# A change to a kernel

A Trainium2 kernel in Tile for eight cores. Each change is traced through the code before it is run; then its result is given, and at the end why.

## The inputs

From the reference program:

~~~python
D_MODEL = 2048
BATCH = 1
SEQ = 512
DEPTH = 1
CONV_GROUPS = 8
CONV_WIDTH = D_MODEL // 2
CONV_K = 3
SGU_GROUPS = 8
SGU_WIDTH = D_MODEL // 2
SGU_GROUP_DIM = SGU_WIDTH // SGU_GROUPS
CHUNK = 128
N_BRANCH = 2
BRANCH_WIDTH = CONV_WIDTH
D_IN = 3 * CONV_WIDTH + 2 * SGU_WIDTH + N_BRANCH * D_MODEL
N_EXPERT_GROUPS = 4
EXPERTS_PER_GROUP = 8
N_EXPERTS = N_EXPERT_GROUPS * EXPERTS_PER_GROUP
TOP_K = 2
D_EXPERT = D_MODEL // 4
MOE_BLOCK = 128
EPS = 1e-6
kernel_name = "hybrid_conv_sgu_hmoe_block"
_drawn_inputs = setup_float32
def setup_float32(seed: int = 0) -> dict:
    key = jax.random.key(0)
    ks = jax.random.split(key, 24)
    def nrm(k, shape, scale):
        return jax.random.normal(k, shape, jnp.float32) * scale
    d = D_MODEL
    return {
        "x": nrm(ks[0], (BATCH, SEQ, d), 1.0),
        "norm1_g": 1.0 + nrm(ks[1], (DEPTH, d), 0.02),
        "w_in": nrm(ks[2], (DEPTH, d, D_IN), d ** -0.5),
        "b_gate": nrm(ks[3], (DEPTH, N_BRANCH * d), 0.02),
        "conv_w": nrm(ks[4], (DEPTH, CONV_K, CONV_WIDTH), CONV_K ** -0.5),
        "ln_v_g": 1.0 + nrm(ks[5], (DEPTH, SGU_WIDTH), 0.02),
        "ln_v_b": nrm(ks[6], (DEPTH, SGU_WIDTH), 0.02),
        "sgu_w": nrm(ks[7], (DEPTH, SGU_GROUPS, CHUNK, CHUNK), CHUNK ** -0.5),
        "sgu_b": 1.0 + nrm(ks[8], (DEPTH, SGU_GROUPS, CHUNK), 0.02),
        "w_branch": nrm(ks[9], (DEPTH, N_BRANCH, BRANCH_WIDTH, d), BRANCH_WIDTH ** -0.5),
        "w_out": nrm(ks[10], (DEPTH, d, d), d ** -0.5),
        "norm2_g": 1.0 + nrm(ks[11], (DEPTH, d), 0.02),
        "router_g": nrm(ks[12], (DEPTH, d, N_EXPERT_GROUPS), d ** -0.5),
        "router_g_b": nrm(ks[13], (DEPTH, N_EXPERT_GROUPS), 0.01),
        "router_e": nrm(ks[14], (DEPTH, d, N_EXPERTS), d ** -0.5),
        "router_e_b": nrm(ks[15], (DEPTH, N_EXPERTS), 0.01),
        "w_gate": nrm(ks[16], (DEPTH, N_EXPERTS, d, D_EXPERT), d ** -0.5),
        "w_up": nrm(ks[17], (DEPTH, N_EXPERTS, d, D_EXPERT), d ** -0.5),
        "w_down": nrm(ks[18], (DEPTH, N_EXPERTS, D_EXPERT, d), D_EXPERT ** -0.5),
        "final_g": 1.0 + nrm(ks[19], (d,), 0.02),
    }
def setup_float32(seed=0):
    import zlib
    import numpy as np
    out = dict(_drawn_inputs(seed))
    spreads = {}
    factors = {'b_gate': 3.573,
     'ln_v_g': 18.981,
     'ln_v_b': 21.524,
     'sgu_b': 14.431,
     'router_g_b': 17.749,
     'router_e_b': 22.021,
     'final_g': 8.479,
     'norm2_g': 4.738}
    for name, (base, spread) in spreads.items():
        noise = np.random.default_rng([zlib.crc32(name.encode()), seed]).standard_normal(out[name].shape)
        drawn = base * np.exp(spread * noise) if base else spread * noise
        out[name] = __import__('jax').numpy.asarray(drawn.astype(out[name].dtype))
    for name, factor in factors.items():
        out[name] = (out[name] * factor).astype(out[name].dtype)
    return out
def setup_inputs():
    return {k: jnp.asarray(v).astype(jnp.bfloat16) for k, v in setup_float32(0).items()}
~~~

## The kernel

This version passes the check below. Parts that the changes do not touch are left out, as marked.

~~~python
import concourse.bass as bass
from concourse import mybir
from concourse.masks import make_identity
from concourse.libnrt import CoreAddress
from concourse.replica_groups import get_dma_mask_from_physical, logical_to_physical_core_id
F32 = mybir.dt.float32
BF = mybir.dt.bfloat16
F16 = mybir.dt.float16
I32 = mybir.dt.int32
U32 = mybir.dt.uint32
AF = mybir.ActivationFunctionType
OP = mybir.AluOpType
AX = mybir.AxisListType
G = [list(range(8))]
KB = 1024
EPS = 1e-6
SC = 2.0 ** -6
ALL = ("core_a", "core_b", "hbm")
def input_shard_spec():
    return {
        "w_gate": (None, ALL, None, None),
        "w_up": (None, ALL, None, None),
# ... lines 23 to 31 left out
def kernel(tc, ins, outs):
    nc = tc.nc
    pid = nc.partition_id()
    V, S, T, P = nc.vector, nc.scalar, nc.tensor, nc.gpsimd
    ybuf = nc.dram_tensor("ybuf", [33, 128, 256], BF)
    ZROW = 4096.0
    ovf = nc.dram_tensor("ovf", [97, 128, 256], BF)
    loads = []
    def load(out, in_, depth=3, eng=None, after=None):
        d = (eng or nc.sync).dma_start(out=out, in_=in_)
        if depth and len(loads) >= depth:
            tc.add_manual_dep(
                d.ins, loads[-depth].ins.name,
                mybir.DependencyInfo(mybir.DependencyClass.Sync, mybir.DependencyReason.DATA),
                reason="bound the loads in flight")
        if after is not None:
            tc.add_manual_dep(
                d.ins, after.ins.name,
                mybir.DependencyInfo(mybir.DependencyClass.Sync, mybir.DependencyReason.DATA),
                reason="leave the queues to the exchange")
        if depth:
            loads.append(d)
        return d
    win = ins["w_in"].rearrange("o (k p) n -> p (o k) n", p=128)
    with tc.sbuf_pool(name="big", bufs=1) as big, tc.sbuf_pool(name="cst", bufs=1) as cst, tc.psum_pool(name="psum", bufs=1) as pp:
        banks = [pp.tile([128, 512], F32, name="bank%d" % i) for i in range(8)]
        turn = {"ps": 0, "pst": 0}
        def ps():
            turn["ps"] += 1
            return banks[turn["ps"] % 6]
        def pst(dt):
            turn["pst"] += 1
            return banks[6 + turn["pst"] % 2][:, 0:256].bitcast(dt)
        def bt(name, shape, dt, off):
            return big.tile(shape, dt, name=name, offset=off)
# ... lines 67 to 70 left out
        def ct(name, shape, dt):
            return cst.tile(shape, dt, name=name)
# ... lines 73 to 81 left out
        fgbc = ct("fgbc", [128, 256], BF)
# ... lines 83 to 97 left out
        V.tensor_copy(out=id16[:], in_=id32[:])
# ... lines 99 to 111 left out
        V.tensor_copy(out=idb[:], in_=id32[:])
# ... lines 113 to 116 left out
        Y = nc.sync
# ... lines 118 to 147 left out
        for q in range(2):
            load(w_out[:, q * 8:(q + 1) * 8, :], ins["w_out"].rearrange("o (k p) n -> p (o k) n", p=128)[:, q * 8:(q + 1) * 8, :])
        Y.dma_start(out=g2bc[:], in_=ins["norm2_g"][0:1, bass.ds(pid * 256, 256)].broadcast_to([128, 256]))
        Y.dma_start(out=rbias[:, 0:4], in_=ins["router_g_b"][0:1, :].broadcast_to([128, 4]))
        Y.dma_start(out=rbias[:, 4:36], in_=ins["router_e_b"][0:1, :].broadcast_to([128, 32]))
        Y.dma_start(out=rt[:, :, 0:4], in_=ins["router_g"][0, bass.ds(pid * 256, 256), :].rearrange("(k p) n -> p k n", p=128))
        Y.dma_start(out=rt[:, :, 4:36], in_=ins["router_e"][0, bass.ds(pid * 256, 256), :].rearrange("(k p) n -> p k n", p=128))
        Y.dma_start(out=fgbc[:], in_=ins["final_g"].rearrange("(o d) -> o d", o=1)[0:1, bass.ds(pid * 256, 256)].broadcast_to([128, 256]))
        if True:
            with tc.sbuf_pool(name="mix", bufs=1) as mx:
                def mt(name, shape, dt, bufs=1):
                    return mx.tile(shape, dt, name=name, tag=name, bufs=bufs)
                with tc.collective(replica_groups=G, shared_outs=[st_all[:], y_all[:], m_all[:]], sems=6) as cc:
                    V.memset(onesel[:], 1.0)
                    P.affine_select(out=onesel[:], in_=onesel[:], pattern=[[1, 8], [0, 128]], compare_op=OP.is_equal, fill=0.0, base=0, channel_multiplier=-1)
                    P.iota(tab[:], pattern=[[128, 32]], base=-1, channel_multiplier=0, allow_small_or_imprecise_dtypes=True)
                    V.memset(tab[:].rearrange("p (r l) -> p r l", l=4)[:, :, 3], 1e6)
                    def small_cols(r0, r1):
                        pt = pst(BF)
                        T.transpose(pt[:, 0:r1 - r0], rows[r0:r1, :], idb[r0:r1, r0:r1])
                        V.tensor_copy(out=cols[:, r0:r1], in_=pt[:, 0:r1 - r0])
# ... lines 169 to 172 left out
                    pv = ps()
                    def vmm(k):
                        T.matmul(pv[:], lhsT=wins["v"][:, k, :], rhs=xnT[:, k, :], start=(k == 0), stop=(k == 15))
                    for k in range(16):
# ... lines 177 to 182 left out
                        if k % 4 == 0:
                            c = k // 4
                            for t in range(4):
                                S.activation(out=junk[:], in_=x_tok[:, t, c * 512:(c + 1) * 512], func=AF.Square, accum_out=ssc[:, t, c:c + 1])
                    vmm(14)
                    vmm(15)
                    def proj(w, c0=0):
                        p = ps()
                        for k in range(16):
                            T.matmul(p[:], lhsT=w[:, k, c0:c0 + 128], rhs=xnT[:, k, :], start=(k == 0), stop=(k == 15))
                        return p
                    V.tensor_reduce(out=ss[:], in_=ssc[:], axis=AX.X, op=OP.add)
                    V.tensor_scalar(ss[:], ss[:], 1.0 / 2048, EPS, op0=OP.mult, op1=OP.add)
                    P.tensor_tensor(out=ss[:], in0=ss[:], in1=nhalf[:], op=OP.pow)
# ... lines 197 to 200 left out
                    prb = ps()
                    T.matmul(prb[:], lhsT=ones_b[:], rhs=diag[:].rearrange("p a b -> p (a b)"), start=True, stop=True)
                    rbc = mt("rbc", [128, 512], F32)
                    rbc2 = bt("rbc2", [128, 512], F32, 148 * KB)
# ... lines 205 to 207 left out
                    V.tensor_tensor(out=tv[:], in0=pv[:], in1=rbc[:], op=OP.mult)
                    S.activation(out=gv[:], in_=tv[:], func=AF.Gelu_apprx_tanh)
                    gu = mt("gu", [128, 512], F32)
                    V.tensor_tensor(out=gu[:], in0=pu[:], in1=rbc[:], op=OP.mult)
                    S.activation(out=gu[:], in_=gu[:], func=AF.Gelu_apprx_tanh)
                    V.tensor_tensor(out=rbc2[:], in0=rbc[:], in1=rbc[:], op=OP.mult)
                    V.tensor_scalar(xmine[:], x_tok[:, :, bass.ds(pid * 256, 256)], SC, None, op0=OP.mult)
# ... lines 215 to 222 left out
                    for t in range(4):
                        V.bn_stats(out=st[:, t, :], in_=vt[:, t, :])
                    cc.remote_dma_broadcast_einops(st_all[:], st[:].rearrange("p a b -> p (a b)"), remote_sem=cc.sems[0], repeat="R p f -> S p R f")
                    cc.wait_inc(cc.sems[0], 16, acquire=[st_all[:]])
                    cpre = bt("cpre", [128, 512], F32, 152 * KB)
                    V.tensor_tensor(out=cpre[:], in0=pc[:], in1=rbc2[:], op=OP.mult)
# ... lines 229 to 232 left out
                    y = mt("y", [128, 2, 512], F16)
                    def send_y(r):
                        cc.remote_dma_broadcast_einops(y_all[:, :, r, :], y[:, r, :], remote_sem=cc.sems[1 + r], repeat="R p f -> S p R f")
                        cc.wait_inc(cc.sems[1 + r], 16, acquire=[y_all[:, :, r, :]])
                    pxa = proj(wins["a"])
                    xc = mt("xc", [128, 514], F32)
# ... lines 239 to 259 left out
                    gs = {}
                    def gate(d, r):
                        pg = proj(gw[r], d * 128)
                        g = bt("g%d%d" % (d, r), [128, 512], F16, (88 + 2 * d + r) * KB)
                        tg = mt("tg", [128, 512], F32, 2)
                        V.tensor_tensor(out=tg[:], in0=pg[:], in1=rbc[:], op=OP.mult)
                        S.activation(out=g[:], in_=tg[:], func=AF.Sigmoid, bias=cols[:, 32 + 2 * r + d:33 + 2 * r + d])
                        gs[d, r] = g
                    gate(0, 0)
                    pm = ps()
                    for t in range(4):
                        T.matmul(pm[:, t * 128:(t + 1) * 128], lhsT=vh[:, t, :], rhs=wsT[:], start=True, stop=False)
                        T.matmul(pm[:, t * 128:(t + 1) * 128], lhsT=ones_r[:], rhs=sgb[:], start=False, stop=True)
                    V.scalar_tensor_tensor(y[:, 1, :], pm[:], SC, gu[:], op0=OP.mult, op1=OP.mult)
                    send_y(1)
                    m = bt("m", [128, 2, 512], F16, 136 * KB)
                    def branch(d, c0, c1, sem):
                        tmp = []
                        for r in range(2):
                            pbr = ps()
                            for k in range(8):
                                T.matmul(pbr[:, 0:c1 - c0], lhsT=w_br[:, r * 8 + k, d * 128:(d + 1) * 128], rhs=y_all[:, k, r, c0:c1], start=(k == 0), stop=(k == 7))
                            tt = bt("br%d%d" % (r, c1 - c0), [128, c1 - c0], F32, (138 + 2 * r) * KB)
                            V.tensor_tensor(out=tt[:], in0=pbr[:, 0:c1 - c0], in1=gs[d, r][:, c0:c1], op=OP.mult)
                            tmp.append(tt)
                        V.tensor_tensor(out=m[:, d, c0:c1], in0=tmp[0][:], in1=tmp[1][:], op=OP.add)
                        cc.remote_dma_broadcast_einops(m_all[:, :, d, c0:c1], m[:, d, c0:c1], remote_sem=sem, repeat="R p f -> S p R f")
                        cc.wait_inc(sem, 16, acquire=[m_all[:, :, d, c0:c1]])
                    gate(0, 1)
                    gate(1, 0)
                    branch(0, 0, 512, cc.sems[3])
                    gate(1, 1)
                    branch(1, 0, 256, cc.sems[4])
                    branch(1, 256, 512, cc.sems[5])
                    m_send = cc.last_trigger
                hTok = bt("hTok", [128, 8, 4, 256], BF, 160 * KB)
                with tc.collective(replica_groups=G, shared_outs=[lg_all[:], hTok[:]], sems=3) as cc:
                    hg = bt("hg", [128, 4, 256], F16, 152 * KB)
                    hb = bt("hb", [128, 4, 256], BF, 154 * KB)
# ... lines 299 to 301 left out
                    phs = [ps() for t in range(4)]
                    def hmm(d, t):
                        for r in range(8):
                            T.matmul(phs[t][:, 0:256], lhsT=m_all[:, r, d, t * 128:(t + 1) * 128], rhs=w_out[:, 2 * r + d, :], start=(d + r == 0), stop=(d + r == 8))
                    def residual(t):
                        V.tensor_tensor(out=h[:, t, :], in0=phs[t][:, 0:256], in1=xmine[:, t, :], op=OP.add)
                        V.tensor_tensor(out=hg[:, t, :], in0=h[:, t, :], in1=g2bc[:], op=OP.mult)
                        S.activation(out=jh[:], in_=h[:, t, :], func=AF.Square, accum_out=prt[:, 16 + t:17 + t])
                    def flip(t):
                        pt = pst(F16)
                        for d in range(2):
                            T.transpose(pt[:, d * 128:(d + 1) * 128], hg[:, t, d * 128:(d + 1) * 128], id16[:])
                        S.copy(out=hgT[:, :, t * 128:(t + 1) * 128], in_=pt[:, 0:256].rearrange("p (d c) -> p d c", d=2))
                    def logits(t):
                        for d in range(2):
                            T.matmul(pl[:, t * 36:(t + 1) * 36], lhsT=hgT[:, d, t * 128:(t + 1) * 128], rhs=rt[:, d, :], start=(d == 0), stop=(d == 1))
# ... lines 318 to 329 left out
                    residual(3)
                    flip(2)
                    logits(1)
                    flip(3)
                    logits(2)
                    logits(3)
                    plv = pl[:, 0:144].rearrange("p (t n) -> p t n", n=36)
                    V.tensor_copy(out=prt[:, 20:148].rearrange("p (t n) -> p t n", n=32), in_=plv[:, :, 4:36])
                    S.copy(out=prt[:, 0:16].rearrange("p (t n) -> p t n", n=4), in_=plv[:, :, 0:4])
                    cc.remote_dma_broadcast_einops(lg_all[:], prt[:], remote_sem=cc.sems[0], repeat="R p f -> S p R f")
                    cc.wait_inc(cc.sems[0], 16, acquire=[lg_all[:]])
                    for t in range(0, 4, 2):
                        V.tensor_copy(out=hb[:, t:t + 2, :], in_=hg[:, t:t + 2, :])
                        cc.remote_dma_broadcast_einops(hTok[:, :, t:t + 2, :], hb[:, t:t + 2, :], remote_sem=cc.sems[1 + t // 2], repeat="R p t f -> S p R t f")
                        cc.wait_inc(cc.sems[1 + t // 2], 16, acquire=[hTok[:, :, t:t + 2, :]])
                    last_send = cc.last_trigger
        order.__exit__(None, None, None)
        wg, wu, wd = [], [], []
        for e in range(4):
            o = 48 * KB * (e % 3)
            a = bt("wg%d" % e, [128, 16, 512], BF, o)
            b = bt("wu%d" % e, [128, 16, 512], BF, o + 16 * KB)
            c = bt("wd%d" % e, [128, 4, 2048], BF, o + 32 * KB)
            for w, n in ((a, "w_gate"), (b, "w_up")):
                src = ins[n][0, e].rearrange("(k p) n -> p k n", p=128)
                for q in range(8):
                    load(w[:, q * 2:(q + 1) * 2, :], src[:, q * 2:(q + 1) * 2, :], depth=4,
                         after=None if e == 0 else m_send if e == 1 and n == "w_gate" else last_send)
            src = ins["w_down"][0, e].rearrange("(k p) n -> p k n", p=128)
            for q in range(4):
                load(c[:, :, q * 512:(q + 1) * 512], src[:, :, q * 512:(q + 1) * 512], after=last_send if e else None)
            wg.append(a), wu.append(b), wd.append(c)
        fin = bt("fin", [128, 8, 4, 129], F32, 48 * KB)
        y3 = bt("y3", [128, 8, 256], BF, 65 * KB)
        with tc.sbuf_pool(name="moe", bufs=1) as mo:
            def mt(name, shape, dt, bufs=1):
                return mo.tile(shape, dt, name=name, tag=name, bufs=bufs)
            order = tc.manual_schedule(engines={mybir.EngineType.DVE, mybir.EngineType.PE})
            order.__enter__()
            lg = mt("lg", [128, 148], F32)
            lgr = lg_all[:].rearrange("p r f -> p f r")
            V.tensor_reduce(out=lg[:, 0:20], in_=lgr[:, 0:20, :], axis=AX.X, op=OP.add)
            rstd = mt("rstd", [128, 4], F32)
            V.tensor_scalar(rstd[:], lg[:, 16:20], 1.0 / 2048, EPS * SC * SC, op0=OP.mult, op1=OP.add)
            P.tensor_tensor(out=rstd[:], in0=rstd[:], in1=nhalf[:], op=OP.pow)
            V.tensor_reduce(out=lg[:, 20:148], in_=lgr[:, 20:148, :], axis=AX.X, op=OP.add)
            Lg = lg[:, 0:16].rearrange("p (t n) -> p t n", n=4)
            Le = lg[:, 20:148].rearrange("p (t n) -> p t n", n=32)
            V.tensor_tensor(out=Lg, in0=Lg, in1=rstd[:].unsqueeze(2).broadcast_to([128, 4, 4]), op=OP.mult)
            V.tensor_tensor(out=Le, in0=Le, in1=rstd[:].unsqueeze(2).broadcast_to([128, 4, 32]), op=OP.mult)
            V.tensor_tensor(out=Lg, in0=Lg, in1=rbias[:, 0:4].unsqueeze(1).broadcast_to([128, 4, 4]), op=OP.add)
            V.tensor_tensor(out=Le, in0=Le, in1=rbias[:, 4:36].unsqueeze(1).broadcast_to([128, 4, 32]), op=OP.add)
            gm = mt("gm", [128, 4], F32)
            V.tensor_reduce(out=gm[:], in_=Lg, axis=AX.X, op=OP.max)
            goh = mt("goh", [128, 4, 4], F32)
            gf = mt("gf", [128, 4], F32)
            ex = mt("ex", [128, 4, 4], F32)
            V.tensor_tensor(out=goh[:], in0=Lg, in1=gm[:].unsqueeze(2).broadcast_to([128, 4, 4]), op=OP.is_equal)
            V.tensor_tensor(out=ex[:], in0=Lg, in1=gm[:].unsqueeze(2).broadcast_to([128, 4, 4]), op=OP.subtract)
            V.tensor_tensor(out=goh[:], in0=goh[:], in1=dsc[:].unsqueeze(1).broadcast_to([128, 4, 4]), op=OP.mult)
            V.tensor_reduce(out=gf[:], in_=goh[:], axis=AX.X, op=OP.max)
            V.tensor_tensor(out=goh[:], in0=goh[:], in1=gf[:].unsqueeze(2).broadcast_to([128, 4, 4]), op=OP.is_equal)
            V.tensor_scalar(goh[:], goh[:], 1e30, -1e30, op0=OP.mult, op1=OP.add)
            V.tensor_tensor(out=Le.rearrange("p t (g j) -> p t g j", j=8), in0=Le.rearrange("p t (g j) -> p t g j", j=8),
# ... lines 394 to 403 left out
            M = mt("M", [128, 4, 32], BF)
# ... lines 405 to 407 left out
            V.tensor_tensor(out=M[:], in0=Mj[0][:], in1=Mj[1][:], op=OP.add)
            pk = banks[7][:, 0:160].rearrange("p (t e) -> p t e", e=32)
            for u in range(4):
                T.matmul(pk[:, 4, :], lhsT=ones_b[:], rhs=M[:, u, :], start=(u == 0), stop=(u == 3))
            for t in range(4):
                T.matmul(pk[:, t, :], lhsT=tri[:], rhs=M[:, t, :], start=True, stop=(t == 0))
                for u in range(t):
                    T.matmul(pk[:, t, :], lhsT=ones_b[:], rhs=M[:, u, :], start=False, stop=(u == t - 1))
            cnti = mt("cnti", [1, 5], I32)
            V.tensor_scalar(cnti[:, 0:4], pk[0:1, 4, bass.ds(pid * 4, 4)], 1.0, 128.0, op0=OP.max, op1=OP.min)
            V.tensor_reduce(out=cnti[:, 4:5], in_=pk[0:1, 4, :], axis=AX.X, op=OP.max)
            r1 = mt("r1", [128, 4, 4], F32)
            V.tensor_tensor(out=r1[:], in0=pk[:, 0:4, bass.ds(pid * 4, 4)], in1=M[:, :, bass.ds(pid * 4, 4)], op=OP.mult)
            sel = mt("sel", [128, 4, 4, 128], BF)
            def build_sel(e):
                for t in range(4):
                    V.tensor_scalar(sel[:, e, t, :], iota128[:], r1[:, t, e:e + 1], rstd[:, t:t + 1], op0=OP.is_equal, op1=OP.mult)
            build_sel(0)
            build_sel(1)
            E = mybir.EngineType
# ... lines 428 to 431 left out
            with tc.collective(replica_groups=G, shared_outs=[ybuf[:]], sems=3) as cc:
                order = tc.manual_schedule(engines={mybir.EngineType.PE, mybir.EngineType.DVE, mybir.EngineType.Activation})
                order.__enter__()
                psel = [banks[i][:].rearrange("p (a b) -> p a b", b=128) for i in range(4)]
                pgu = [banks[4 + i][:].rearrange("p (a b) -> p a b", b=128) for i in range(2)]
                pdn = banks[6:8]
                xs, srs = {}, {}
                def select(e):
                    sr = T.shape_register(e)
                    T.move_shape([sr], [[(1, cntr[e])]])
                    srs[e] = sr
                    xs[e] = bt("xsel%d" % e, [128, 16, 128], BF, (144 + 4 * e) * KB)
                    for q in range(4):
                        for k4 in range(4):
                            k = q * 4 + k4
                            for t in range(4):
                                T.matmul(psel[q][:, k4, :].shape_from_register(sr), lhsT=hTok[:, k // 2, t, (k % 2) * 128:(k % 2 + 1) * 128],
                                         rhs=sel[:, e, t, :].shape_from_register(sr), start=(t == 0), stop=(t == 3))
                        (V.tensor_copy if q % 2 else S.copy)(out=xs[e][:, q * 4:(q + 1) * 4, :], in_=psel[q])
                hTs = {}
                def gate_up(e):
                    sr = srs[e]
                    for w, p in ((wg, pgu[0]), (wu, pgu[1])):
                        for j in range(4):
                            for k in range(16):
                                T.matmul(p[:, j, :].shape_from_register(sr), lhsT=w[e][:, k, j * 128:(j + 1) * 128],
                                         rhs=xs[e][:, k, :].shape_from_register(sr), start=(k == 0), stop=(k == 15))
                    sg = mt("sg", [128, 4, 128], BF)
                    hTs[e] = mt("hT", [128, 4, 128], BF, 2)
                    S.activation(out=sg[:], in_=pgu[0], func=AF.Silu)
                    V.tensor_tensor(out=hTs[e][:], in0=pgu[1], in1=sg[:], op=OP.mult)
                def down(e):
                    ye = bt("ye%d" % e, [128, 4, 512], BF, (144 + 4 * e) * KB)
                    for n in range(4):
                        p = pdn[n % 2]
                        for j in range(4):
                            T.matmul(p[:], lhsT=hTs[e][:, j, :], rhs=wd[e][:, j, n * 512:(n + 1) * 512], start=(j == 0), stop=(j == 3))
                        if n % 2:
                            V.tensor_scalar(ye[:, n, :], p[:], ws[:, e:e + 1], None, op0=OP.mult)
                        else:
                            S.activation(out=ye[:, n, :], in_=p[:], func=AF.Copy, scale=ws[:, e:e + 1])
                    src = ye[:].rearrange("p a (b c) -> p (a b) c", c=256)
                    if e < 3:
                        dst = ybuf[0:32].rearrange("(r l) p c -> r l p c", l=4)[:, e]
                        cc.remote_dma_broadcast_einops(dst, src, remote_sem=cc.sems[e], rearrange="R p S c -> S R p c")
                        cc.wait_inc(cc.sems[e], 16, acquire=[dst])
                    else:
                        cc.remote_dma_broadcast_einops(y3[:], src, remote_sem=cc.sems[0], rearrange="R p S c -> S p R c")
                        cc.wait_inc(cc.sems[0], 16, acquire=[y3[:]])
                select(0)
                select(1)
                rk = mt("rk", [128, 5, 32], F32)
                V.tensor_copy(out=rk[:], in_=pk)
                gwt = mt("gwt", [128, 4], F32)
                w1 = mt("w1", [128, 4], F32)
                w2 = mt("w2", [128, 4], F32)
                S.activation(out=ex[:], in_=ex[:], func=AF.Exp)
                V.tensor_reduce(out=gwt[:], in_=ex[:], axis=AX.X, op=OP.add)
                V.reciprocal(out=gwt[:], in_=gwt[:])
                V.tensor_tensor(out=w2[:], in0=top[:, :, 1], in1=top[:, :, 0], op=OP.subtract)
                S.activation(out=w2[:], in_=w2[:], func=AF.Exp)
                V.tensor_scalar(w1[:], w2[:], 1.0, None, op0=OP.add)
                V.reciprocal(out=w1[:], in_=w1[:])
                V.scalar_tensor_tensor(w1[:], w1[:], SC, gwt[:], op0=OP.mult, op1=OP.mult)
                V.reciprocal(out=gwt[:], in_=rstd[:])
                V.tensor_tensor(out=w1[:], in0=w1[:], in1=gwt[:], op=OP.mult)
                V.tensor_tensor(out=w2[:], in0=w2[:], in1=w1[:], op=OP.mult)
                W = mt("W", [128, 4, 4], F32)
                W2 = mt("W2", [128, 4, 4], F32)
                Wb = mt("Wb", [128, 4, 4], BF)
                own = bass.ds(pid * 4, 4)
                V.tensor_tensor(out=W[:], in0=Mj[0][:, :, own], in1=w1[:].unsqueeze(2).broadcast_to([128, 4, 4]), op=OP.mult)
                V.tensor_tensor(out=W2[:], in0=Mj[1][:, :, own], in1=w2[:].unsqueeze(2).broadcast_to([128, 4, 4]), op=OP.mult)
                V.tensor_tensor(out=Wb[:], in0=W[:], in1=W2[:], op=OP.add)
                for e in (2, 3):
                    build_sel(e)
                gate_up(0)
                pw = banks[6][:, 0:4]
                for e in range(4):
                    for t in range(4):
                        T.matmul(pw[:, e:e + 1], lhsT=sel[:, e, t, :], rhs=Wb[:, t, e:e + 1], start=(t == 0), stop=(t == 3))
                ws = mt("ws", [128, 4], F32)
                V.tensor_copy(out=ws[:], in_=pw)
                select(2)
                select(3)
                r3 = mt("r3", [128, 4, 8], F16)
                wave3 = lambda a: a.rearrange("p t (r l) -> p t r l", l=4)[:, :, :, 3]
                V.tensor_tensor(out=r3[:], in0=wave3(rk[:, 0:4, :]), in1=wave3(M[:]), op=OP.mult)
                down(0)
                pr = banks[6][:, 0:256].bitcast(F16)
                for t in range(4):
                    T.transpose(pr[0:8, t * 128:(t + 1) * 128], r3[:, t, :], id16[:])
# ... lines 524 to 532 left out
                for j in range(2):
                    V.tensor_tensor(out=tm[:], in0=Mj[j][:], in1=rk[:, 0:4, :], op=OP.mult)
                    V.tensor_reduce(out=ro[:], in_=tm[:], axis=AX.X, op=OP.add)
                    V.tensor_scalar(hi[:], ro[:], 128.5, 1e6, op0=OP.is_ge, op1=OP.mult)
                    V.tensor_tensor(out=ro[:], in0=ro[:], in1=hi[:], op=OP.add)
                    V.tensor_tensor(out=tm[:], in0=Mj[j][:], in1=tab[:].unsqueeze(1).broadcast_to([128, 4, 32]), op=OP.mult)
                    V.tensor_reduce(out=hi[:], in_=tm[:], axis=AX.X, op=OP.add)
                    V.tensor_tensor(out=ro[:], in0=ro[:], in1=hi[:], op=OP.add)
                    V.tensor_scalar(rowi[:, :, j], ro[:], ZROW, None, op0=OP.min)
                gate_up(1)
                down(1)
                oneh = bt("oneh", [128, 8, 512], BF, 76 * KB)
                def build_oneh(r0, r1):
                    for r in range(r0, r1):
                        p = banks[r % 4]
                        T.matmul(p[:], lhsT=onesel[:, r, :], rhs=rT[:], start=True, stop=True)
                        V.tensor_scalar(oneh[:, r, :], p[:], iotap[:, 0:1], None, op0=OP.is_equal)
                build_oneh(0, 4)
                gate_up(2)
                build_oneh(4, 8)
                down(2)
                order.__exit__(None, None, None)
            Wr = 384
            with tc.If(cntr[4] > 128):
                with tc.collective(replica_groups=G, shared_outs=[ovf[:]], sems=1) as cc:
                    total = 0
                    turn2 = [0]
                    def bank():
                        turn2[0] += 1
                        return banks[turn2[0] % 7]
                    oz = bt("oz", [128, 256], BF, 88 * KB)
                    V.memset(oz[:], 0.0)
                    P.dma_start(out=ovf[96], in_=oz[:])
                    for e in range(4):
# ... lines 567 to 582 left out
                        for k in range(16):
                            p = bank()
                            for t in range(4):
                                T.matmul(p[:, 0:Wr], lhsT=hTok[:, k // 2, t, (k % 2) * 128:(k % 2 + 1) * 128], rhs=osel[:, t, :], start=(t == 0), stop=(t == 3))
                            (V.tensor_copy if k % 2 else S.copy)(out=ox[:, k, :], in_=p[:, 0:Wr])
                        for j in range(4):
                            pa, pb2 = bank(), bank()
                            for w, p in ((og, pa), (ou, pb2)):
                                for k in range(16):
                                    T.matmul(p[:, 0:Wr], lhsT=w[:, k, j * 128:(j + 1) * 128], rhs=ox[:, k, :], start=(k == 0), stop=(k == 15))
                            S.activation(out=osg[:], in_=pa[:, 0:Wr], func=AF.Silu)
                            V.tensor_tensor(out=ohT[:, j, :], in0=pb2[:, 0:Wr], in1=osg[:], op=OP.mult)
                        pw = banks[7]
                        for a in range(3):
                            for t in range(4):
                                T.matmul(pw[:, a:a + 1], lhsT=osel[:, t, a * 128:(a + 1) * 128], rhs=Wb[:, t, e:e + 1], start=(t == 0), stop=(t == 3))
                        V.tensor_copy(out=ows[:], in_=pw[:, 0:3])
                        for a in range(3):
                            oy = bt("oy", [128, 2048], BF, 72 * KB)
                            for n in range(4):
                                p = bank()
                                for j in range(4):
                                    T.matmul(p[:], lhsT=ohT[:, j, a * 128:(a + 1) * 128], rhs=od[:, j, n * 512:(n + 1) * 512], start=(j == 0), stop=(j == 3))
                                V.tensor_scalar(oy[:, n * 512:(n + 1) * 512], p[:], ows[:, a:a + 1], None, op0=OP.mult)
                            dst = ovf[0:96].rearrange("(r l) p c -> r l p c", l=12)[:, e * 3 + a]
                            total += cc.remote_dma_broadcast_einops(dst, oy[:].rearrange("p (b c) -> p b c", c=256), remote_sem=cc.sems[0], rearrange="R p S c -> S R p c")
                    cc.wait_inc(cc.sems[0], total, acquire=[ovf[:]])
                    otm = bt("otm", [128, 4, 32], F32, 89 * KB)
                    orow = bt("orow", [128, 4], F32, 90 * KB)
                    olow = bt("olow", [128, 4], F32, 91 * KB)
                    oidx = bt("oidx", [128, 4, 2], U32, 92 * KB)
                    orows = ovf[:].rearrange("a p f -> (a p) f")
                    for j in range(2):
                        V.tensor_tensor(out=otm[:], in0=Mj[j][:], in1=rk[:, 0:4, :], op=OP.mult)
                        V.tensor_reduce(out=orow[:], in_=otm[:], axis=AX.X, op=OP.add)
                        V.tensor_scalar(olow[:], orow[:], 128.5, 1e6, op0=OP.is_le, op1=OP.mult)
                        V.tensor_tensor(out=orow[:], in0=orow[:], in1=olow[:], op=OP.add)
                        V.scalar_tensor_tensor(orow[:], ixf[:, :, j], float(Wr), orow[:], op0=OP.mult, op1=OP.add)
                        V.tensor_scalar(oidx[:, :, j], orow[:], -129.0, 96.0 * 128, op0=OP.add, op1=OP.min)
                    for t in range(4):
                        for j in range(2):
                            og = bt("ogt", [128, 256], BF, 84 * KB + 512 * (2 * t + j))
                            P.indirect_dma_start(out=og[:], out_offset=None, in_=orows,
                                                 in_offset=bass.IndirectOffsetOnAxis(ap=oidx[:, t, j:j + 1], axis=0))
                            V.tensor_tensor(out=h[:, t, :], in0=h[:, t, :], in1=og[:], op=OP.add)
            with tc.collective(replica_groups=G, shared_outs=[y3[:], fin[:]], sems=5) as cc:
                order = tc.manual_schedule(engines={E.PE, E.DVE, E.Activation})
                order.__enter__()
                gate_up(3)
                down(3)
                gt = [[bt("gt%d%d" % (t, j), [128, 256], BF, 88 * KB + 512 * (2 * t + j)) for j in range(2)] for t in range(4)]
                yrows = ybuf[:].rearrange("a p f -> (a p) f")
                for t in range(4):
                    for j in range(2):
                        P.indirect_dma_start(out=gt[t][j][:], out_offset=None, in_=yrows,
                                             in_offset=bass.IndirectOffsetOnAxis(ap=rowi[:, t, j:j + 1], axis=0))
                        V.tensor_tensor(out=h[:, t, :], in0=h[:, t, :], in1=gt[t][j][:], op=OP.add)
                fout = bt("fout", [128, 4, 129], F32, 92 * KB)
                jk = mt("jk", [128, 256], BF)
                sq = mt("sq", [128, 4], F32)
                rs = mt("rs", [128, 4], F32)
                V.memset(sq[:], 1.0)
                S.activation(out=rs[:], in_=sq[:], func=AF.Sqrt)
                o = bt("o", [128, 4, 8, 256], BF, 94 * KB + 512)
                orr = outs[0].rearrange("o (t p) d -> p (o t) d", p=128)
                for t in range(4):
                    p = banks[t]
                    for r in range(8):
                        T.matmul(p[:, 0:256], lhsT=oneh[:, r, t * 128:(t + 1) * 128], rhs=y3[:, r, :], start=(r == 0), stop=(r == 7))
                    V.tensor_tensor(out=h[:, t, :], in0=p[:, 0:256], in1=h[:, t, :], op=OP.add)
                    S.activation(out=jk[:], in_=h[:, t, :], func=AF.Square, accum_out=fout[:, t, 128:129])
                    V.tensor_tensor(out=fout[:, t, 0:128].bitcast(BF), in0=h[:, t, :], in1=fgbc[:], op=OP.mult)
                order.__exit__(None, None, None)
                for arm in tc.SwitchCoreId([E.Pool, E.DVE, E.Activation, E.SP], n=128):
                    rank = arm.logical % 8
                    place = [logical_to_physical_core_id(arm.logical - rank + r, arm.node_id_4) for r in range(8)]
                    to = CoreAddress.from_physical(place[0])
                    masks = [get_dma_mask_from_physical(q, place[0]) for q in place]
                    for t in range(4):
                        cc.remote_dma(fin[:, rank, t, :], fout[:, t, :], remote_sem=cc.sems[1 + t],
                                      pid=to.pnc, routing_id=to.rid, dma_engine_mask=masks[rank])
                    if rank:
                        continue
                    for t in range(4):
                        cc.wait_inc(cc.sems[1 + t], sum(q.bit_count() for q in masks), acquire=[fin[:, :, t, :]])
                    order = tc.manual_schedule(engines={E.DVE, E.Activation})
                    order.__enter__()
                    for t in range(4):
                        V.tensor_reduce(out=sq[:, t:t + 1], in_=fin[:, :, t, 128], axis=AX.X, op=OP.add)
                        V.tensor_scalar(sq[:, t:t + 1], sq[:, t:t + 1], 1.0 / 2048, EPS * SC * SC, op0=OP.mult, op1=OP.add)
                        S.activation(out=sq[:, t:t + 1], in_=sq[:, t:t + 1], func=AF.Sqrt)
                        V.reciprocal(out=rs[:, t:t + 1], in_=sq[:, t:t + 1])
                        V.tensor_scalar(o[:, t], fin[:, :, t, 0:128].bitcast(BF), rs[:, t:t + 1], None, op0=OP.mult)
                        nc.sync.dma_start(out=orr[:, t, :], in_=o[:, t].rearrange("p r c -> p (r c)"))
                    order.__exit__(None, None, None)
~~~

## The check

Each version is built for the chip and then run in the instruction-level simulator with its race detector on. The run must end, and the outputs must be finite and agree with the reference within bounds. A version can fail by a data race, a semaphore race, a deadlock, NaN or inf, wrong values, a read of memory that it has not written, or a refusal by the build. The simulator fills memory that was never written with NaN and refuses most reads of bytes that still belong to an earlier tile. Tile gives a tile its slot at its first write; tiles of one tag take their slots in the order in which the code first writes them, while other ready work may be reordered; a deadlock over slots is found when the kernel is built. The race detector takes semaphore waits and drains, with what follows from them, as order. Queue order serves between TensorE's matmuls and transposes, except in the row-tile case below; on another engine it does not order a compute instruction's write after an earlier compute instruction's read, whatever the distance. It also counts as data races, when nothing orders them, two engines on one PSUM bank and 32-partition quadrant, reads included; two matmuls from different row tiles of one tiling mode into one bank and quadrant; and two Pool instructions in which different Q7 cores both read or both write the same 16 partitions, the cores being counted from each operand's start partition. A wait on an engine's compute instruction covers its earlier compute instructions. Most reads of SBUF or PSUM bytes last written under another tensor's name are refused, padding included.

## Change 1, to the kernel above

~~~diff
--- before.py
+++ after.py
@@ -357,10 +357,11 @@
                          after=None if e == 0 else m_send if e == 1 and n == "w_gate" else last_send)
             src = ins["w_down"][0, e].rearrange("(k p) n -> p k n", p=128)
             for q in range(4):
-                load(c[:, :, q * 512:(q + 1) * 512], src[:, :, q * 512:(q + 1) * 512], after=last_send if e else None)
+                part = (slice(None), q) if e == 3 else (slice(None), slice(None), slice(q * 512, (q + 1) * 512))
+                load(c[part], src[part], after=last_send if e else None)
             wg.append(a), wu.append(b), wd.append(c)
-        fin = bt("fin", [128, 8, 4, 129], F32, 48 * KB)
-        y3 = bt("y3", [128, 8, 256], BF, 65 * KB)
+        fin = [bt("fin%d" % t, [128, 8, 129], F32, 48 * KB + 4128 * t) for t in range(4)]
+        y3 = [bt("y3%d" % i, [128, 8, 128], BF, (65 + 2 * i) * KB) for i in range(2)]
         with tc.sbuf_pool(name="moe", bufs=1) as mo:
             def mt(name, shape, dt, bufs=1):
                 return mo.tile(shape, dt, name=name, tag=name, bufs=bufs)
@@ -471,13 +472,10 @@
                         else:
                             S.activation(out=ye[:, n, :], in_=p[:], func=AF.Copy, scale=ws[:, e:e + 1])
                     src = ye[:].rearrange("p a (b c) -> p (a b) c", c=256)
-                    if e < 3:
+                    if True:
                         dst = ybuf[0:32].rearrange("(r l) p c -> r l p c", l=4)[:, e]
                         cc.remote_dma_broadcast_einops(dst, src, remote_sem=cc.sems[e], rearrange="R p S c -> S R p c")
                         cc.wait_inc(cc.sems[e], 16, acquire=[dst])
-                    else:
-                        cc.remote_dma_broadcast_einops(y3[:], src, remote_sem=cc.sems[0], rearrange="R p S c -> S p R c")
-                        cc.wait_inc(cc.sems[0], 16, acquire=[y3[:]])
                 select(0)
                 select(1)
                 rk = mt("rk", [128, 5, 32], F32)
@@ -625,11 +623,26 @@
                             P.indirect_dma_start(out=og[:], out_offset=None, in_=orows,
                                                  in_offset=bass.IndirectOffsetOnAxis(ap=oidx[:, t, j:j + 1], axis=0))
                             V.tensor_tensor(out=h[:, t, :], in0=h[:, t, :], in1=og[:], op=OP.add)
-            with tc.collective(replica_groups=G, shared_outs=[y3[:], fin[:]], sems=5) as cc:
+            with tc.collective(replica_groups=G, shared_outs=[q[:] for q in y3 + fin], sems=6) as cc:
                 order = tc.manual_schedule(engines={E.PE, E.DVE, E.Activation})
                 order.__enter__()
                 gate_up(3)
-                down(3)
+                wv = wd[3][:].rearrange("p j (s h c) -> p j h s c", h=2, c=128)
+                pq = [banks[i] for i in (6, 7, 0, 1)]
+                ye = [bt("yl%d" % i, [128, 8, 128], BF, (156 + 2 * i) * KB) for i in range(2)]
+                for j in range(4):
+                    for q in range(4):
+                        T.matmul(pq[q][:].rearrange("p (s c) -> p s c", c=128), lhsT=hTs[3][:, j, :],
+                                 rhs=wv[:, j, q // 2, (q % 2) * 4:(q % 2) * 4 + 4, :], start=(j == 0), stop=(j == 3))
+                for q in range(4):
+                    dst = ye[q // 2][:, (q % 2) * 4:(q % 2) * 4 + 4, :].rearrange("p s c -> p (s c)")
+                    if q % 2:
+                        V.tensor_scalar(dst, pq[q][:], ws[:, 3:4], None, op0=OP.mult)
+                    else:
+                        S.activation(out=dst, in_=pq[q][:], func=AF.Copy, scale=ws[:, 3:4])
+                for i in range(2):
+                    cc.remote_dma_broadcast_einops(y3[i][:], ye[i][:], remote_sem=cc.sems[4 + i], rearrange="R p S c -> S p R c")
+                    cc.wait_inc(cc.sems[4 + i], 16, acquire=[y3[i][:]])
                 gt = [[bt("gt%d%d" % (t, j), [128, 256], BF, 88 * KB + 512 * (2 * t + j)) for j in range(2)] for t in range(4)]
                 yrows = ybuf[:].rearrange("a p f -> (a p) f")
                 for t in range(4):
@@ -637,7 +650,7 @@
                         P.indirect_dma_start(out=gt[t][j][:], out_offset=None, in_=yrows,
                                              in_offset=bass.IndirectOffsetOnAxis(ap=rowi[:, t, j:j + 1], axis=0))
                         V.tensor_tensor(out=h[:, t, :], in0=h[:, t, :], in1=gt[t][j][:], op=OP.add)
-                fout = bt("fout", [128, 4, 129], F32, 92 * KB)
+                fout = [bt("fout%d" % t, [128, 129], F32, 92 * KB + 516 * t) for t in range(4)]
                 jk = mt("jk", [128, 256], BF)
                 sq = mt("sq", [128, 4], F32)
                 rs = mt("rs", [128, 4], F32)
@@ -645,13 +658,19 @@
                 S.activation(out=rs[:], in_=sq[:], func=AF.Sqrt)
                 o = bt("o", [128, 4, 8, 256], BF, 94 * KB + 512)
                 orr = outs[0].rearrange("o (t p) d -> p (o t) d", p=128)
+                for i in range(40):
+                    T.matmul(banks[6][:, 0:128], lhsT=oneh[:, 0, 0:128], rhs=oneh[:, 1, 0:128], start=True, stop=True)
+                def combine(t, i):
+                    for r in range(8):
+                        T.matmul(banks[2 + t][:, i * 128:(i + 1) * 128], lhsT=oneh[:, r, t * 128:(t + 1) * 128], rhs=y3[i][:, r, :], start=(r == 0), stop=(r == 7))
                 for t in range(4):
-                    p = banks[t]
-                    for r in range(8):
-                        T.matmul(p[:, 0:256], lhsT=oneh[:, r, t * 128:(t + 1) * 128], rhs=y3[:, r, :], start=(r == 0), stop=(r == 7))
+                    combine(t, 0)
+                for t in range(4):
+                    p = banks[2 + t]
+                    combine(t, 1)
                     V.tensor_tensor(out=h[:, t, :], in0=p[:, 0:256], in1=h[:, t, :], op=OP.add)
-                    S.activation(out=jk[:], in_=h[:, t, :], func=AF.Square, accum_out=fout[:, t, 128:129])
-                    V.tensor_tensor(out=fout[:, t, 0:128].bitcast(BF), in0=h[:, t, :], in1=fgbc[:], op=OP.mult)
+                    S.activation(out=jk[:], in_=h[:, t, :], func=AF.Square, accum_out=fout[t][:, 128:129])
+                    V.tensor_tensor(out=fout[t][:, 0:128].bitcast(BF), in0=h[:, t, :], in1=fgbc[:], op=OP.mult)
                 order.__exit__(None, None, None)
                 for arm in tc.SwitchCoreId([E.Pool, E.DVE, E.Activation, E.SP], n=128):
                     rank = arm.logical % 8
@@ -659,19 +678,20 @@
                     to = CoreAddress.from_physical(place[0])
                     masks = [get_dma_mask_from_physical(q, place[0]) for q in place]
                     for t in range(4):
-                        cc.remote_dma(fin[:, rank, t, :], fout[:, t, :], remote_sem=cc.sems[1 + t],
+                        cc.remote_dma(fin[t][:, rank, :], fout[t][:], remote_sem=cc.sems[t],
                                       pid=to.pnc, routing_id=to.rid, dma_engine_mask=masks[rank])
                     if rank:
                         continue
                     for t in range(4):
-                        cc.wait_inc(cc.sems[1 + t], sum(q.bit_count() for q in masks), acquire=[fin[:, :, t, :]])
+                        cc.wait_inc(cc.sems[t], sum(q.bit_count() for q in masks), acquire=[fin[t][:]])
                     order = tc.manual_schedule(engines={E.DVE, E.Activation})
                     order.__enter__()
                     for t in range(4):
-                        V.tensor_reduce(out=sq[:, t:t + 1], in_=fin[:, :, t, 128], axis=AX.X, op=OP.add)
+                        V.tensor_reduce(out=sq[:, t:t + 1], in_=fin[t][:, :, 128], axis=AX.X, op=OP.add)
                         V.tensor_scalar(sq[:, t:t + 1], sq[:, t:t + 1], 1.0 / 2048, EPS * SC * SC, op0=OP.mult, op1=OP.add)
                         S.activation(out=sq[:, t:t + 1], in_=sq[:, t:t + 1], func=AF.Sqrt)
                         V.reciprocal(out=rs[:, t:t + 1], in_=sq[:, t:t + 1])
-                        V.tensor_scalar(o[:, t], fin[:, :, t, 0:128].bitcast(BF), rs[:, t:t + 1], None, op0=OP.mult)
+                        V.tensor_scalar(o[:, t, 0:5], fin[t][:, 0:5, 0:128].bitcast(BF), rs[:, t:t + 1], None, op0=OP.mult)
+                        S.activation(out=o[:, t, 5:8], in_=fin[t][:, 5:8, 0:128].bitcast(BF), func=AF.Copy, scale=rs[:, t:t + 1])
                         nc.sync.dma_start(out=orr[:, t, :], in_=o[:, t].rearrange("p r c -> p (r c)"))
                     order.__exit__(None, None, None)
~~~

### Trace

1. The diff in order.
   - `w_down` load: for `e == 3`, the pieces go by row block `q` instead of by 512 columns.
   - `fin` becomes four tiles at 48 KB + 4128·t. `y3` becomes two tiles at 65 and 67 KB.
   - `down`: the `else` arm for expert 3 goes; sems[e] stays for e < 3.
   - Last collective: six sems; an inline down for expert 3 in banks 6, 7, 0, 1; tiles `yl0` and `yl1` at 156 and 158 KB; two broadcasts on sems[4] and sems[5].
   - `fout` becomes four tiles at 92 KB + 516·t.
   - 40 filler matmuls go to bank 6; `combine` uses banks 2 to 5 in two column halves.
   - Arms: `fin[t]`, sems[t], and the last scaling split between DVE and ACT.

2. `part = (slice(None), q) if e == 3`. Both `c[:, q]` and `src[:, q]` are [128, 2048], for q = 0..3, covering the four row blocks once each. `wd3` sits at 48·(3%3) + 32 = 32 KB, as before. All of it is written before a matmul reads it. Closed.

3. `fin%d` is 8·129·4 = 4128 bytes, which is 129·32. The starts are 49152, 53280, 57408 and 61536, and the end is 65664, under 66560 (65 KB). Each `y3` is 8·128·2 = 2048 bytes: 65 to 67 and 67 to 69 KB. `oneh` starts at 76 KB. They overlay `wg1` and `wu1`, last used by `gate_up(1)`, as the old `fin` and `y3` did. No overlap here.

4. Does the column split match its reader? `"p j (s h c) -> p j h s c"` with h=2, c=128 gives s=8. Output q takes h = q//2 and four values of s. First: q=0 is h 0, s 0..3 in bank 6. Middle: q=2 is h 1, s 0..3 in bank 0. Last: q=3 is h 1, s 4..7 in bank 1. rhs is [128, 4, 128], 512 columns, one bank. `dst` is `ye[q // 2]` at the same s, so `ye[h][:, s, :]` holds columns 256s + 128h + c. The broadcast gives core S its slice s=S. `combine(t, i)` puts half i at columns 128i. The pieces agree.

5. Can the interleaved groups clear each other? With j outside, four groups are open at once, but each is in its own bank. The Trainium skill's PSUM page makes the cleared region one bank by written quadrants, so no other partial sum is touched. Bank 4/5 results of `gate_up(3)` are consumed by the Silu and the multiply before `combine` writes there, through Tile's dependencies. Banks 0 and 1 were read out in `build_oneh`, and in the overflow arm if taken.

6. In `combine`, half 0 ends with r=7 before half 1 opens in the same bank. The later start clears bits, not data, and no later matmul adds to half 0. The DVE reads `p[:, 0:256]` after both. PE then writes the next bank, 3 + t, so the collision case does not arise on the bank being read.

7. The fillers write `banks[6][:, 0:128]` after ACT has read pq[0]; bank dependency makes the PE wait. Operands `oneh[:, 0]` and `oneh[:, 1]` were written by `build_oneh(0, 4)`. Nobody reads the output.

8. `yl0` and `yl1` are 2048 bytes each, in 156 to 160 KB, which is `xsel3`'s space. `xsel3` is last read in `gate_up(3)`, issued earlier, and its reads do not depend on `yl`. ACT and DVE fill each half (q even, q odd) before its broadcast.

9. Semaphores: sems[4] and sems[5] get 16 each and are waited on once each. sems[0..3] receive only `remote_dma` increments at rank 0, waited to the sum of mask bits. Six sems also served the first collective. No index is shared by two senders' phases.

10. ACT in the arms: `o[:, t, 5:8]` from `fin[t][:, 5:8, 0:128].bitcast(BF)` is [128, 3, 256], scaled by `rs[:, t:t + 1]`. Copy with a pointer scale appears in `down`. DVE writes `rs` first; Tile orders the cross-engine read. The DVE takes 0:5, so all eight parts exist before the output DMA. ACT is among the arm's engines.

11. `fout` remains: `[128, 129]` F32 is 516 bytes, at 92 KB + 516·t. Starts are 94208, 94724, 95240 and 95756. Is 516 a safe stride? SBUF tiles are padded to 32 bytes per partition, so 516 becomes 544. fout0 then holds 94208 to 94752, while fout1 begins at 94724: 28 bytes overlap. fout1 reaches 95268 past fout2's 95240, and fout2 past fout3 likewise. The end, 95756 + 544 = 96300, is below `o` at 96768. The printed fixed offsets elsewhere are multiples of 512, or 4128, which is already a multiple of 32, so no other adjacent pair runs into its padding.

12. What follows from the overlap? A tile takes its place at its first write, and an overlapped place is free only when the earlier tile's last access is done. For t=0, ACT writes `fout[0][:, 128:129]` and DVE writes `fout[0][:, 0:128]`. The last reader of fout0 is `cc.remote_dma(fin[0]..., fout[0][:]...)`, in the arms after `order.__exit__`. For t=1, ACT's first write of fout1 needs fout0's padding back. That waits for a send traced after the whole loop, inside a block scheduled as a unit that also sends fout1, fout2 and fout3. Those sends need the writes that are waiting. That is a cycle: fout1's write waits for fout0's release, which waits for the arms, which wait for fout1's write. The old single `fout` tile had no such neighbour.

13. Could it be harmless? If tiles at explicit offsets were kept unpadded, 516 would fit exactly and no byte would be shared. The printed lines do not show how the offset path treats padding or an offset that is not a multiple of 32 (94724 mod 32 is 4). A builder refusal on that alignment is the other possible form. The element rule, 4 bytes for F32, is met by 516.

14. Weighing: steps 2 to 10 leave shapes, banks and semaphores consistent. The one fault is the 516-byte stride of four tiles that must all live until the sends. With padded extents it is certain on every schedule and is met while building, as a slot wait that can never end. A pass is left only if explicit offsets escape the padding. The forecast is a deadlock found at build.

Verdict before the run: it deadlocks (chance of passing: 35 in 100).

### Result

The version was refused by the build.

~~~text
AssertionError: offset=94724 for "fout1" in pool "big" must be at least 0 and a multiple of 32, the tile's alignment
~~~

## Trying a fix

Step 13 names this refusal: `fout1` in pool `big` gets 94724 from `92 * KB + 516 * t`, 4 past a multiple of 32. The repair is step 11's padded size, 544, as stride. `fin`, `y3`, `yl` and `o` already start on multiples of 32.

~~~diff
--- before.py
+++ after.py
@@ -651,5 +651,5 @@
                                              in_offset=bass.IndirectOffsetOnAxis(ap=rowi[:, t, j:j + 1], axis=0))
                         V.tensor_tensor(out=h[:, t, :], in0=h[:, t, :], in1=gt[t][j][:], op=OP.add)
-                fout = [bt("fout%d" % t, [128, 129], F32, 92 * KB + 516 * t) for t in range(4)]
+                fout = [bt("fout%d" % t, [128, 129], F32, 92 * KB + 544 * t) for t in range(4)]
                 jk = mt("jk", [128, 256], BF)
                 sq = mt("sq", [128, 4], F32)
~~~

The starts become 94208, 94752, 95296 and 95840, all multiples of 32, and each is the padded end of the tile before. The last ends at 96384, below `o` at 96768, so neither refusal nor slot cycle remains. The build stopped early, so the two-half combine, the moved semaphores and the split scaling are still unrun. Their banks, shapes and counts recount cleanly, which makes a pass likely. Chance of passing: 85 in 100.

The patched version passed the check.

The run confirms that, with starts 32 bytes aligned, the whole of change 1 builds and agrees with the reference, though the patched version was not run on a chip. The patch cures the fault for the check. It adds no order and gives up no part of the change, only 28 more bytes between starts. Whether explicit placements reserve padding stays unproven.

## Why change 1 failed

The deciding rule comes from the builder's message: a tile placed by an explicit offset must start on its alignment, 32 here. The Trainium skill's SBUF page asks only that an operand start at a multiple of its element size, which is weaker. Before the change the single `fout` had one start, `92 * KB`, and its 516-byte rows lay inside the tile, so no row's start was a tile placement.

On a chip. The build refuses this version, so no program exists and nothing reaches a chip.

The trace in hindsight. Step 11 found the guilty line and stride, but concluded an overlap of padding. Step 13 computed "94724 mod 32 is 4" and called a refusal "the other possible form". Step 14 nevertheless ranked the deadlock first, and its condition for a pass, that explicit offsets escape the padding, would not have been enough: the start is misaligned with or without padding.

The order of checks was missed. An offset fixed in the call can be tested before any slot or release is considered, so a misaligned start comes ahead of step 12's cycle. Step 13 set the remainder beside the 4-byte element rule, which governs operands, and gave it too little weight. The other printed offsets, all multiples of 32 by step 11's own account, pointed towards the stricter rule.

Step 12's cycle was never tested. The build ended at the assertion, and the patched version spaces the tiles by 544, which also removes the overlap on which that cycle rests. Neither run shows whether the padding of a tile with an explicit offset claims bytes.

To carry over. When one tile is split into several placed at explicit `offset=` values, take each start modulo the tile's alignment, 32 here, as well as checking overlap. A stride equal to the row's exact bytes, such as 516, fails this builder's alignment check unless it is itself a multiple of 32.
